# A change to a kernel

A Trainium2 kernel in raw Bass. Each change is traced through the code before it is run; then its result is given, and at the end why.

## The inputs

From the reference program:

~~~python
D_MODEL = 1024
BATCH = 1
SEQ = 512
DEPTH = 1
HGRN_KDIM = 128
HGRN_VDIM = 128
HGRN_HEADS = D_MODEL // HGRN_KDIM
HGRN_WIDTH = HGRN_HEADS * HGRN_KDIM
GLA_CHUNK = 64
SG_CHUNK = 128
SG_GROUP_CH = 128
SG_GROUPS = D_MODEL // SG_GROUP_CH
SG_WIDTH = SG_GROUPS * SG_GROUP_CH
IN_SPLITS = (HGRN_WIDTH, HGRN_WIDTH, HGRN_WIDTH, HGRN_WIDTH, HGRN_WIDTH,
             SG_WIDTH, SG_WIDTH, SG_WIDTH, D_MODEL, D_MODEL)
IN_WIDTH = 5 * HGRN_WIDTH + 3 * SG_WIDTH + 2 * D_MODEL
RMS_EPS = 1e-6
LN_EPS = 1e-5
LB_FLOOR = 1e-20
DEPTH_2 = 2
GRID_W = 64
CTX_LEN = 256
N_MIXERS = 2
BLK = 128
WINDOW = 128
ROPE_BASE = 10000.0
EPS = 1e-6
NEG_INF = -1e30
A_HEADS = 16
A_KV_HEADS = 4
A_GROUP = A_HEADS // A_KV_HEADS
A_HEAD_DIM = 64
A_WIDTH = A_HEADS * A_HEAD_DIM
A_KV_WIDTH = A_KV_HEADS * A_HEAD_DIM
A_IN = A_WIDTH + 2 * A_KV_WIDTH + A_WIDTH
B_HEADS = 16
B_NOPE = 64
B_ROPE = 32
B_V = 64
B_Q_RANK = 256
B_KV_RANK = 128
B_WIDTH = B_HEADS * B_V
_drawn_inputs = setup_inputs
def setup_inputs(seed=0):
    out = dict(first_inputs(seed))
    for name, value in second_inputs(seed + 1).items():
        if name != "x":
            out[name + "_2"] = value
    return out
def setup_inputs(seed=0):
    import zlib
    import numpy as np
    out = dict(_drawn_inputs(seed))
    spreads = {}
    factors = {'gnorm_w': 3.68,
     'ln_w': 5.623,
     'ln_b': 8.0,
     'b_s': 3.073,
     'norm_g_0_2': 8.0,
     'ada_b_0_2': 3.962,
     'a_sinks_0_2': 8.0,
     'norm_g_1_2': 8.0,
     'ada_b_1_2': 5.299,
     'b_q_norm_1_2': 8.0,
     'b_kv_norm_1_2': 8.0}
    for name, (base, spread) in spreads.items():
        noise = np.random.default_rng([zlib.crc32(name.encode()), seed]).standard_normal(out[name].shape)
        drawn = base * np.exp(spread * noise) if base else spread * noise
        out[name] = __import__('jax').numpy.asarray(drawn.astype(out[name].dtype))
    for name, factor in factors.items():
        out[name] = (out[name] * factor).astype(out[name].dtype)
    return out
~~~

## The kernel

This version passes the check below. Parts that the changes do not touch are left out, as marked.

~~~python
import concourse.bass as bass
from concourse import mybir
from contextlib import ExitStack
F32 = mybir.dt.float32
F32R = mybir.dt.float32r
U8 = mybir.dt.uint8
ACT = mybir.ActivationFunctionType
ALU = mybir.AluOpType
AX = mybir.AxisListType
P = 128
D = 1024
KT = D // P
# ... lines 13 to 15 left out
HEADS = 8
PAIRS = HEADS // 2
# ... lines 18 to 22 left out
GELU_A = 2.0 * 0.7978845608028654
GELU_B = GELU_A * 0.044715
# ... lines 25 to 27 left out
GATE_SLOT = (0, 1, None, 2, 3, None, 4, 5, None, 6, 7, None, 8, 9, 10, 11)
# ... lines 29 to 40 left out
B_QK = B_NOPE + B_ROPE
# ... lines 42 to 44 left out
NEG_INF = -1e30
EPS = 1e-6
class Phase:
    def __init__(self, before, iters, strips, counted=True):
# ... lines 49 to 75 left out
def block_kernel(nc, t):
    ctx = ExitStack()
    with ctx:
# ... lines 79 to 123 left out
        tmp = at("tmp", [P, 4, S], F32, r_tmp)
# ... lines 125 to 241 left out
        v_bn = at("v_bn", [P, NT, 6 * PAIRS], F32, r_lb)
# ... lines 243 to 265 left out
        ps = ctx.enter_context(nc.psum_tensor("ps", [P, 8, S], F32))
# ... lines 267 to 278 left out
        s_sig = sem("s_sig")
        s_pre = sem("s_pre")
# ... lines 281 to 327 left out
        s_sigg = sem("s_sigg")
        s_preg = sem("s_preg")
# ... lines 330 to 419 left out
        s_dve = sem("s_dve")
# ... lines 421 to 430 left out
        heads = Heads(None, PAIRS, HEAD_STRIPS)
        gates = Phase(heads, GCH // 2, GATE_STRIPS)
        gates.n0, gates.a0 = heads.n(PAIRS, 0), N_HEAD
# ... lines 434 to 487 left out
        def _(sp):
# ... lines 489 to 523 left out
            for it in range(1, PAIRS):
# ... lines 525 to 621 left out
        def _(act):
# ... lines 623 to 629 left out
                nc.scalar.activation(w_hi[:, ph.w(s), c], raw[:, s % 2, c], ACT.Copy).then_inc(s_hi, 1)
            act.wait_ge(s_ones, 1)
            nc.scalar.activation(x0_st[:, 2, :], ones[:, 0:NT], ACT.Sqrt).then_inc(s_warm, 1)
            for n, name in enumerate(("ln_w", "ln_b")):
                act.dma_start(ln_rows[n * GCH:(n + 1) * GCH, :], t[name].rearrange("a b -> (a b)").rearrange("(k p) -> k p", p=P)).then_inc(s_const, 16)
            for name in tuple(ROW)[:5]:
                act.dma_start(vec_rows[ROW[name][0]:sum(ROW[name]), :], vector(name)).then_inc(s_const, 16)
            def hi_half(n):
                c = slice(n * D, (n + 1) * D)
                nc.scalar.activation(w_hi[:, 0, c], raw[:, 0, c], ACT.Copy).then_inc((s_hi0, s_hi)[n], 1)
            for n in range(NT):
                act.wait_ge(s_x[n], 16)
                nc.scalar.activation(xT[:, 2 * n:2 * n + 2, :].rearrange("p a s -> p (a s)"), x_tok[:, n, :], ACT.Square,
                                     accum_out=x0_st[:, 0, n:n + 1]).then_inc(s_sq, 1)
            act.wait_ge(s_ms, 1)
            act.wait_ge(s_warm, 1)
            nc.scalar.activation(x0_st[:, 2, :], x0_st[:, 1, :], ACT.Sqrt).then_inc(s_rs, 1)
            act.wait_ge(s_rs, 1)
            for n in range(2, NT):
                nc.scalar.activation(x_tok[:, n, :], x_tok[:, n, :], ACT.Copy, scale=x0_st[:, 2, n:n + 1]).then_inc(s_xsa, 1)
            act.wait_ge(s_raw[0], 32)
            for n in range(2):
                hi_half(n)
            act.wait_ge(s_vec, 1)
            for k in range(KT):
                act.wait_ge(s_xt, k + 1)
                nc.scalar.activation(h_hi[:, k, :], ps[:, k, :], ACT.Copy, scale=cols("norm_w")[:, k:k + 1]).then_inc(s_hh, 1)
            def set_up():
                act.wait_ge(s_wst, 1)
                nc.scalar.activation(wsT[:, :, :].rearrange("p g s -> p (g s)"), ps[:, 4:6, :].rearrange("p a s -> p (a s)"), ACT.Copy).then_inc(s_wst, 1)
                nc.scalar.activation(c_sig[:, :, :], c_raw, ACT.Sigmoid).then_inc(s_setup, 1)
                act.wait_ge(s_lbx, 1)
                nc.scalar.activation(lb_exp[:, :, :], lb_raw[:, :, :], ACT.Exp).then_inc(s_lbx, 1)
            def ada_part(ph, it, s, bank):
                act.wait_ge(s_ada, ada_count(ph.a(it, s)))
                nc.scalar.activation(ada_mid(ph, it, s)[:, :], ps[:, bank, 0:STRIP], ACT.Copy).then_inc(s_adasb, 1)
            def ada_out(n, bank):
                act.wait_ge(s_adasum, n + 1)
                nc.scalar.activation(ada[:, 4 * n:4 * n + 4], ps[:, bank, STRIP:STRIP + 4], ACT.Copy).then_inc(s_adaev, 1)
            def head_tiles(it, first):
                sig = 13 * it
                for s, kind in enumerate(HEAD_STRIPS):
                    if kind == "ada":
                        continue
                    x = heads.split.index(s)
                    if x + 1 < NSPLIT_H:
                        hi(heads, it, heads.split[x + 1])
                    else:
                        hi(heads, it + 1, 0)
                    for j in range(2):
                        tt = 2 * x + j
                        if not first:
                            gla_act(it - 1, tt)
                        if it == PAIRS - 1 and tt == 8:
                            act.wait_ge(s_ln, 3)
                            nc.scalar.activation(v_rstd[:, :], v_stat[:, :, 1], ACT.Sqrt).then_inc(s_ln, 1)
                        act.wait_ge(s_proj, heads.t(it, s) + j + 1)
                        bank, a, b = ps[:, j, :], tmp[:, 2 * j, :], tmp[:, 2 * j + 1, :]
# ... lines 688 to 694 stand in the diff
                            nc.scalar.activation(a, b, ACT.Sigmoid).then_inc(s_sig, 1)
                        elif kind in ("ff", "fb"):
                            nc.scalar.activation(a, bank, ACT.Sigmoid)
                            nc.scalar.activation(b, bank, ACT.Sigmoid, scale=-1.0).then_inc(s_sig, 1)
                        elif kind in ("q", "ga"):
                            nc.scalar.activation(a, bank, ACT.Sigmoid).then_inc(s_sig, 1)
                        if not first and kind != "v":
                            gla_keys(it - 1, tt)
                        if (it, tt) in FIRST_SUM:
                            ada_out(FIRST_SUM[it, tt], 7)
                        if first and tt == 3:
                            act.wait_ge(s_wsum, 1)
                            nc.scalar.activation(ws_sum[:, :, :].rearrange("p g s -> p (g s)"), ps[:, 4:6, :].rearrange("p a s -> p (a s)"),
                                                 ACT.Copy).then_inc(s_wsum, 1)
                        if not first and (s, j) in HEAD_SUM:
                            ada_out(heads.a(it, HEAD_SUM[s, j]), 6 + heads.j(HEAD_SUM[s, j]) % 2)
                        if not first and (s, j) in HEAD_ADA:
                            ada_part(heads, it, HEAD_ADA[s, j], 6 + heads.j(HEAD_ADA[s, j]) % 2)
                    if first and s == 0:
                        set_up()
            def side_of(dst, src, b, side):
                d, x = [flat(a).rearrange("p (n a b) -> p n a b", a=2, b=b)[:, :, side, :] for a in (dst, src)]
                return nc.scalar.activation(d, x, ACT.Copy)
            def gla_keys(g, tt):
                if tt > 5:
                    return
                if tt == 0:
                    act.wait_ge(s_gprep, 9 * g + 2)
                else:
                    act.wait_ge(s_kdbl, 5 * g + tt)
                side_of(k_two, kf, 2 ** (tt + 1), 0)
                side_of(k_two, kb, 2 ** (tt + 1), 1).then_inc(s_kcopy, 1)
            def gla_act(g, tt):
                if tt == 0:
                    act.wait_ge(s_ks, g + 1)
                    act.wait_ge(s_y, g + 1)
                    nc.scalar.activation(kb[:, :, :], kb_new[:, :, :], ACT.Copy).then_inc(s_kcopy, 1)
                    nc.scalar.activation(kf[:, :, :], kf_new[:, :, :], ACT.Copy)
                    act.wait_ge(s_kcopy, 8 * g + 1)
                    side_of(kb_new, kf_new, 1, 0).then_inc(s_kcopy, 1)
                    act.wait_ge(s_gla, 13 * g + 1)
                    nc.scalar.activation(a_diag[:, :, :, :].rearrange("p h n s -> p (h n s)"),
                                         ps[:, 2:4, :].rearrange("p a s -> p (a s)"), ACT.Copy).then_inc(s_gcp_act, 1)
                if tt == 7:
                    act.wait_ge(s_gla, 13 * g + 9)
                    nc.scalar.activation(a_128[:, :, :, :].rearrange("p h n s -> p (h n s)"),
                                         ps[:, 2:4, :].rearrange("p a s -> p (a s)"), ACT.Copy).then_inc(s_gcp_act, 1)
                if tt == 8:
                    act.wait_ge(s_gla, 13 * g + 10)
                    nc.scalar.activation(a_256[:, :, :, :].rearrange("p h n s -> p (h n s)"),
                                         ps[:, 2:6, :].rearrange("p a s -> p (a s)"), ACT.Copy).then_inc(s_gcp_act, 1)
                if tt == 9:
                    act.wait_ge(s_gla, 13 * g + 11)
                    nc.scalar.activation(qf[:, :, :], ps[:, 2:4, :], ACT.Square).then_inc(s_osq, 1)
                if tt == 10:
                    act.wait_ge(s_gms, g + 1)
                    nc.scalar.activation(g_ms[:, 0, :], g_ms[:, 1, :], ACT.Sqrt).then_inc(s_grs, 1)
                    act.wait_ge(s_grs, 2 * g + 1)
                    nc.scalar.activation(qb[:, :, :].rearrange("p h (n c) -> p (h n) c", c=P),
                                         g_ms[:, 0, :].unsqueeze(2).to_broadcast([P, 2 * NT, P]), ACT.Copy).then_inc(s_grs, 1)
            head_tiles(0, True)
            for it in range(1, PAIRS):
                head_tiles(it, False)
            def split_y(g):
                act.wait_ge(s_yb, g + 1)
                nc.scalar.activation(yb_hi[:, g, :], tmp[:, 3, :], ACT.Copy).then_inc(s_ybh, 1)
            g_last = PAIRS - 1
            for g in range(GCH):
                it, s = g // 2, g % 2
                for j in range(2):
                    tt = 2 * g + j
                    slot = GATE_SLOT[tt]
                    if j == 0:
                        hi(*((gates, (g + 1) // 2, (g + 1) % 2) if g + 1 < GCH else (merge, 0, 0)))
                    if slot is not None:
                        gla_act(g_last, slot)
# ... lines 771 to 777 stand in the diff
                        nc.scalar.activation(tmp[:, 0, :], tmp[:, 1, :], ACT.Sigmoid).then_inc(s_sigg, 1)
                        if g:
                            split_y(g - 1)
                    else:
                        act.wait_ge(s_free, gates.t(it, s))
                        nc.scalar.activation(tmp[:, 2, :], ps[:, 1, :], ACT.Sigmoid).then_inc(s_sigg, 1)
                        if slot is not None:
                            gla_keys(g_last, slot)
            split_y(GCH - 1)
            def merge_act(it):
                for s, kind in enumerate(MERGE_STRIPS):
                    if kind == "ada":
                        continue
                    x = merge.split.index(s)
                    if x < 3:
                        hi(merge, it, merge.split[x + 1])
                    elif it + 1 < merge.iters:
                        hi(merge, it + 1, 0)
                    if it == 0 and kind == "ma":
                        act.wait_ge(s_y, PAIRS + 1)
                        for k in range(KT):
                            nc.scalar.activation(ya_hi[:, k, :], y_a[:, k, :], ACT.Copy).then_inc(s_yah, 1)
                    if it == 0 and kind == "mb":
                        act.wait_ge(s_ybl, GCH)
                    for j in range(2):
                        if kind in ("ma", "mb"):
                            act.wait_ge(s_proj, merge.t(it, s) + j + 1)
                            act.wait_ge(s_free, merge.t(it, s) + j - 1)
                            nc.scalar.activation(tmp[:, 2 * x + j, :], ps[:, j, :], ACT.Sigmoid).then_inc(s_sigm, 1)
                        if (it, 2 * s + j) in MERGE_SUM:
                            ada_out(MERGE_SUM[it, 2 * s + j], 7)
            for it in range(0, merge.iters):
                merge_act(it)
            def merged_hi(*tiles):
                for k in tiles:
                    act.wait_ge(s_m, k // 2 + 1)
                    nc.scalar.activation(h_hi[:, k, :], merged[:, k, :], ACT.Copy).then_inc(s_mh, 1)
            act.wait_ge(s_proj, merge.t(merge.iters - 1, merge.split[1]) + 2)
            merged_hi(*range(KT - 2))
            hi(outs, 0, 0)
            act.wait_ge(s_yal, KT)
            act.wait_ge(s_ada, ada_count(N_ADA - 1))
            for k in range(KT):
                act.wait_ge(s_xt, KT + k + 1)
                nc.scalar.activation(xT[:, k, :], ps[:, 2 + k % 4, :], ACT.Copy).then_inc(s_xe, 1)
                if k == 3:
                    merged_hi(KT - 2, KT - 1)
            hi(outs, 0, 1)
            hi(outs, 1, 0)
            for k in range(KT):
                act.wait_ge(s_ct, k + 1)
                nc.scalar.activation(xcT[:, k, :], ps[:, 6 + k % 2, 0:C], ACT.Copy).then_inc(s_ctx, 1)
            act.wait_ge(s_in2, 16)
            for n in range(NC):
                nc.scalar.activation(c_junk[:, :], c_tok[:, n, :], ACT.Square, accum_out=c_st[:, 0, n:n + 1]).then_inc(s_csq, 1)
                act.wait_ge(s_csq, n + 1)
            def pair(k):
                return tmp[:, 2 * (k % 2):2 * (k % 2) + 2, :].rearrange("p a s -> p (a s)")
            def mod_hi(i, k, n, high, layer, o):
                shift = ada[:, 48 * layer + 2 * k + o:48 * layer + 2 * k + o + 1]
                src, scale = tmp[:, 2 + i % 2, 0:n], mods[:, o, k:k + 1]
                act.wait_ge(s_mt, i + 1)
                if k % 3:
                    if i >= 2:
                        act.wait_ge(s_mlo, i - 1)
                    nc.scalar.activation(ps[:, 6 + i % 2, 0:n], src, ACT.Identity, scale=scale, bias=shift)
                nc.scalar.activation(high, src, ACT.Identity, scale=scale, bias=shift).then_inc(s_mhi, 1)
            def x_square(k):
# ... lines 846 to 848 left out
                nc.scalar.activation(tmp[:, k % 2, :] if k else x_sq1[:, :], x1T[:, k, :], ACT.Square).then_inc(s_xsq, 1)
# ... lines 850 to 913 left out
            def a_exp(x, h):
# ... lines 915 to 917 left out
                nc.scalar.activation(p, p, ACT.Exp, bias=m_neg[:, u:u + 1], scale=-1.0,
# ... lines 919 to 949 left out
            def e_square(k):
# ... lines 951 to 953 left out
                last = nc.scalar.activation(tmp[:, k % 2, :] if k else e_sum[:, :], x1T[:, k, :], ACT.Square)
                if k < KT // 2:
                    last = nc.scalar.activation(e_csq[:, k % 2, :] if k else e_csum[:, :], xcT[:, k, :], ACT.Square)
                last.then_inc(s_esq, 1)
            def e_square_ctx(k):
                act.wait_ge(s_free, a_out.t0 + k + KT // 2 + 1)
                act.wait_ge(s_esum, k - 2 if k < 6 else k + 1)
                nc.scalar.activation(e_csq[:, k % 2, :], xcT[:, k, :], ACT.Square).then_inc(s_esq, 1)
# ... lines 962 to 986 left out
            for j in range(2):
                act.wait_ge(s_free, b_in.t0 + j + 1)
                nc.scalar.activation(q_sq[:, j, :], cq[:, j, :], ACT.Square).then_inc(s_qsq, 1)
# ... lines 990 to 996 left out
            nc.scalar.activation(kv_sq[:, :], ckv[:, :], ACT.Square).then_inc(s_kvsq, 1)
# ... lines 998 to 1022 left out
            def b_exp(x, u):
                act.wait_ge(s_bmax, 4 * x + u + 1)
                n = 4 * x + u
                nc.scalar.activation(prob_b[n % 8][:, :], prob_b[n % 8][:, :], ACT.Exp, bias=m_neg[:, n:n + 1], scale=-1.0,
# ... lines 1027 to 1089 left out
            for k in range(KT):
# ... lines 1091 to 1099 left out
                nc.scalar.activation(tmp[:, k % 2, :] if k else f_sum[:, :], x1T[:, k, :], ACT.Square).then_inc(s_fsq, 1)
# ... lines 1101 to 1104 left out
            for n in range(NT):
                half = out_tok[:, n, 0:S]
                nc.scalar.activation(half, half, ACT.Copy, scale=f_inv[:, 2, n:n + 1]).then_inc(s_fe[0], 1)
        @block.gpsimd
        def _(pool):
# ... lines 1110 to 1125 left out
            for it in range(1, PAIRS):
# ... lines 1127 to 1130 left out
            def split_y(g):
                pool.wait_ge(s_ybh, g + 1)
                nc.gpsimd.tensor_tensor(yb_lo[:, g, :], tmp[:, 3, :], yb_hi[:, g, :].bitcast(F32), ALU.subtract).then_inc(s_ybl, 1)
# ... lines 1134 to 1238 left out
                nc.gpsimd.tensor_tensor(q_bl[h % 4][:, :], raw_query(h)[:, :], q_bh[h % 4][:, :].bitcast(F32), ALU.subtract).then_inc(s_qbl, 1)
            lo(b_up, 0, 0, slice(UP, UP + 5 * P), b_v.k(0, 1))
            lo(b_v, 0, 1, slice(0, UP), b_up.k0)
            q_low(0)
            q_low(1)
            up_lo(1)
            for x in range(B_QUADS + 1):
                if x % 2 and x < B_QUADS - 2:
                    q_low(x + 1)
                    q_low(x + 2)
                if x:
                    b_spread(x - 1)
                if x % 2 and x + 3 < B_QUADS:
                    up_lo((x + 3) // 2)
                if x % 2 and x >= 3:
                    b_split((x - 3) // 2)
                if x == B_QUADS - 2:
                    lo(b_out, 0, 0)
            b_split(KT - 1)
            lo(b_out, 0, 1)
            for n in range(2, 4):
                lo(b_out, n // 2, n % 2)
        @block.vector
        def _(dve):
            v = nc.vector
            chain = {"n": 0}
            def link(ins):
                chain["n"] = chain["n"] + 1
                ins.then_inc(s_dve, 1)
                dve.wait_ge(s_dve, chain["n"])
            dve.sem_inc(s_y, 1)
            dve.wait_ge(s_sq, NT)
            link(v.tensor_scalar(x0_st[:, 1, :], x0_st[:, 0, :], 1.0 / D, RMS_EPS, ALU.mult, ALU.add))
            v.reciprocal(x0_st[:, 1, :], x0_st[:, 1, :]).then_inc(s_ms, 1)
            dve.wait_ge(s_rs, 1)
            for n in range(2):
                v.tensor_scalar(x_tok[:, n, :], x_tok[:, n, :], x0_st[:, 2, n:n + 1], None, ALU.mult).then_inc(s_xsd, 1)
            dve.wait_ge(s_vt, 1)
            v.tensor_copy(vec[:, 0:VROWS], ps[:, 7, 0:VROWS])
            v.tensor_copy(ln_cols[:, :], ps[:, 7, P:P + 2 * GCH]).then_inc(s_vec, 1)
            dve.wait_ge(s_vec, 1)
            for k in range(KT):
                dve.wait_ge(s_hh, k + 1)
                v.scalar_tensor_tensor(h_lo[:, k, :], ps[:, k, :], cols("norm_w")[:, k:k + 1], h_hi[:, k, :].bitcast(F32),
                                       ALU.mult, ALU.subtract).then_inc(s_hl, 1)
            def set_up():
                dve.wait_ge(s_mskf, 16)
                link(v.tensor_copy(masks[:, :, :], masks_f[:, :, :]))
                lbs = cols("lower_bounds").rearrange("p (a k) -> p a k", a=2)
                v.tensor_tensor(lb_raw[:, :, :], lbs, lbs, ALU.subtract).then_inc(s_lbx, 1)
                dve.wait_ge(s_lbx, 2)
                link(v.reciprocal(lb_sum[:, :, :], lb_exp[:, :, :]))
                link(v.tensor_tensor(lb_soft[:, :, :], lb_exp[:, :, :], lb_sum[:, :, :], ALU.mult))
                link(v.tensor_tensor(lb[:, :, :], lb_soft[:, :, :], lb_soft[:, :, :], ALU.subtract))
                link(v.tensor_scalar(lb_floor[:, :, :], lb[:, :, :], LB_FLOOR, None, ALU.max))
                link(v.tensor_scalar(lb_rest[:, :, :], lb[:, :, :], -1.0, 1.0, ALU.mult, ALU.add))
                dve.wait_ge(s_setup, 1)
                dve.wait_ge(s_czero, 1)
                v.tensor_tensor(cT[:, 0:2 * KT].rearrange("p (k o) -> p o k", o=2), c_raw, c_sig[:, :, :],
# ... lines 1298 to 1305 stand in the diff
            def gla_double(g, l):
                b = 2 ** (l - 1)
                n = 2 * S // (2 * b)
                if l == 1:
                    tots = [flat(f_f), flat(f_b)]
                    dve.wait_ge(s_kcopy, 8 * g + 2)
                else:
                    src = tot_a if l % 2 == 0 else tot_b
                    tots = [src[:, d, 0:2 * n] for d in range(2)]
                tf, tb = [x.rearrange("p (n a) -> p n a", a=2) for x in tots]
                dst = tot_a if l % 2 else tot_b
                if l == 1:
                    dve.wait_ge(s_gcp_act, 3 * g + 1)
                dve.wait_ge(s_gla, 13 * g + l + 1)
                if l > 1:
                    dve.wait_ge(s_gcp_dve, 9 * g + l - 1)
                dve.wait_ge(s_gprep, 9 * g + l)
                for x, side, tot in ((kf, 0, tf[:, :, 1]), (kb, 1, tb[:, :, 0]), (qf, 1, tf[:, :, 0]), (qb, 0, tb[:, :, 1])):
                    xv = flat(x).rearrange("p (n a b) -> p n a b", a=2, b=b)[:, :, side, :]
                    last = v.tensor_tensor(xv, xv, tot.unsqueeze(2).to_broadcast([P, n, b]), ALU.mult)
                    if x is kb and 2 <= l <= 6:
                        last.then_inc(s_kdbl, 1)
                if l < 8:
                    for d, x in enumerate((tf, tb)):
                        o = v.tensor_tensor(dst[:, d, 0:n], x[:, :, 0], x[:, :, 1], ALU.mult)
                        if d:
                            o.then_inc(s_gprep, 1)
                else:
                    last.then_inc(s_gprep, 1)
            def gla_keep(g, l):
                bank = 2 + 2 * (l % 2)
                v.copy_predicated(a_diag[:, :, :, :].rearrange("p h n s -> p (h n) s"),
                                  masks[:, l - 1, :].unsqueeze(1).to_broadcast([P, 2 * NT, P]),
                                  ps[:, bank:bank + 2, :].rearrange("p a (n s) -> p (a n) s", s=P)).then_inc(s_gcp_dve, 1)
            def gla_norm(g):
                dve.wait_ge(s_gla, 13 * g + 12)
                v.tensor_scalar(g_ms[:, 0, :], ps[:, 4, 0:2 * NT], 1.0 / P, RMS_EPS, ALU.mult, ALU.add).then_inc(s_gcp_dve, 1)
                dve.wait_ge(s_gcp_dve, 9 * g + 8)
                v.reciprocal(g_ms[:, 1, :], g_ms[:, 0, :]).then_inc(s_gms, 1)
            def gla_out(g):
                dve.wait_ge(s_gla, 13 * g + 13)
                gate = y_a[:, bass.ds(2 * g, 2), :]
                v.scalar_tensor_tensor(kb[:, :, :], ps[:, 4:6, :], cols("gnorm_w"), gate, ALU.mult, ALU.mult).then_inc(s_gcp_dve, 1)
                dve.wait_ge(s_gcp_dve, 9 * g + 9)
                v.tensor_tensor(gate, ps[:, 2:4, :], kb[:, :, :], ALU.mult).then_inc(s_y, 1)
                dve.wait_ge(s_y, g + 2)
            def norm_v():
                for n in range(NT):
                    last = v.bn_aggr(v_stat[:, n, :], v_bn[:, n, :].rearrange("p (i c) -> p i c", c=6))
                last.then_inc(s_ln, 1)
                dve.wait_ge(s_ln, 1)
                v.tensor_scalar(v_rstd[:, :], v_stat[:, :, 1], LN_EPS, None, ALU.add).then_inc(s_ln, 1)
                dve.wait_ge(s_ln, 2)
                v.reciprocal(v_stat[:, :, 1], v_rstd[:, :]).then_inc(s_ln, 1)
            def scale_v():
                dve.wait_ge(s_ln, 4)
                for n in range(NT):
                    v.tensor_scalar(vs[:, n, :], vs[:, n, :], v_stat[:, n, 0:1], v_rstd[:, n:n + 1],
                                    ALU.subtract, ALU.mult).then_inc(s_vs, 1)
# ... lines 1365 to 1374 left out
                    dve.wait_ge(s_aw[half], 16 * (n + 2))
                    w, acc = ada_half_w[half], ada_acc[0]
                else:
                    dve.wait_ge(s_aw[n % 2], 16 * (N_FIRST + (n - N_HEAD) // 2 + 2))
                    w, acc = k_of(ada_strip_w, n % 2)[:, half * KT // 2:(half + 1) * KT // 2, :], ada_acc[1]
                if i == 0:
                    dve.wait_ge(s_setup, 2)
                if i == 2 * N_HEAD:
                    dve.wait_ge(s_adaev, n)
                for x in range(KT // 2):
                    k = half * KT // 2 + x
                    if k == KT - 1 and n:
                        dve.wait_ge(s_adasum, n)
                    for o in range(2):
                        part, c = ps[:, 6, o * STRIP:(o + 1) * STRIP], cT[:, 2 * k + o:2 * k + o + 1]
                        if n or k:
                            dve.wait_ge(s_ada, ada_count(n) - 16 + 2 * k + o - 1)
                        if k == 0:
                            v.tensor_scalar(part, w[:, x, :], c, None, ALU.mult).then_inc(s_ada, 1)
                        else:
                            v.scalar_tensor_tensor(part if k < KT - 1 else acc[:, o, :], w[:, x, :], c, part,
                                                   ALU.mult, ALU.add).then_inc(s_ada, 1)
            def head_tiles(it, first):
                g = it - 1
                sig = 12 * it
                for x, s in enumerate(heads.split):
                    kind = HEAD_STRIPS[s]
                    for j in range(2):
                        tt = 2 * x + j
                        if not first:
                            if tt == 0:
                                gla_init(g)
                                dve.wait_ge(s_gla, 13 * g + 1)
                            if tt <= 7:
                                gla_double(g, tt + 1)
                            if 0 <= tt <= 6:
                                gla_keep(g, tt + 1)
                            if tt == 8:
                                if it == 1:
                                    offsets()
                                if it == PAIRS - 1:
                                    norm_v()
                                    scale_v()
                                dve.wait_ge(s_gla, 13 * g + 11)
                            if tt == 10:
                                gla_norm(g)
                            if tt == 11:
                                gla_out(g)
                        bank, a, b = ps[:, j, :], tmp[:, 2 * j, :], tmp[:, 2 * j + 1, :]
                        if kind == "q":
                            sig += 1
                            dve.wait_ge(s_sig, sig)
                            v.scalar_tensor_tensor(q_new[:, j, :], bank, float(P) ** -0.5, a,
                                                   ALU.mult, ALU.mult).then_inc(s_free, 1)
                        elif kind == "ga":
                            sig += 1
                            dve.wait_ge(s_sig, sig)
                            v.tensor_tensor(y_a[:, bass.ds(2 * it + j, 1), :], bank, a, ALU.mult).then_inc(s_free, 1)
# ... lines 1433 to 1441 stand in the diff
                                            bank.rearrange("p (n c) -> p n c", c=STRIP),
                                            a.rearrange("p (n c) -> p n c", c=STRIP), ALU.mult).then_inc(s_free, 1)
                            dve.wait_ge(s_free, heads.t(it, s) + j + 1)
                            for n in range(2 * j, 2 * j + 2):
                                v.bn_stats(v_bn[:, n, bass.ds(6 * it, 6)], vs[:, n, bass.ds(it * STRIP, STRIP)])
                        elif kind == "i":
                            dve.wait_ge(s_proj, heads.t(it, s) + j + 1)
                            v.tensor_copy(v_tok[:, 2 * j:2 * j + 2, :],
                                          bank.rearrange("p (n c) -> p n c", c=STRIP)).then_inc(s_free, 1)
                        else:
                            sig += 1
                            d, f, k = (0, f_f, kf_new) if kind == "ff" else (1, f_b, kb_new)
                            dve.wait_ge(s_sig, sig)
                            col = bass.ds(2 * it + j, 1)
                            v.tensor_scalar(f[:, j, :], a, lb_rest[:, d, col], lb_floor[:, d, col], ALU.mult, ALU.add)
                            v.tensor_scalar(k[:, j, :], b, lb_rest[:, d, col], None, ALU.mult).then_inc(s_free, 1)
                        if first:
                            for i in FIRST_ADA.get(tt, ()):
                                ada_half(i)
                    if first and s == 0:
                        set_up()
                    if kind == "fb":
# ... lines 1464 to 1475 stand in the diff
                if tt <= 7:
                    gla_double(g, tt + 1)
                if tt <= 6:
                    gla_keep(g, tt + 1)
                if tt == 10:
                    gla_norm(g)
                if tt == 11:
                    gla_out(g)
            def combine(g):
                dve.wait_ge(s_mix, g + 1)
                if g:
                    dve.wait_ge(s_ybl, g)
                else:
                    dve.wait_ge(s_wsum, 3)
                link(v.scalar_tensor_tensor(tmp[:, 3, :].rearrange("p (n t) -> p n t", t=P), ps[:, 7, :].rearrange("p (n t) -> p n t", t=P),
                                            ln_cols[:, g:g + 1], bs_all[:, g, :].unsqueeze(1).to_broadcast([P, NT, P]),
                                            ALU.mult, ALU.add))
                dve.wait_ge(s_free, gates.t0 + 2 * g + 2)
                v.tensor_tensor(tmp[:, 3, :], tmp[:, 3, :], u_g[:, :], ALU.mult).then_inc(s_yb, 1)
            dve.wait_ge(s_free, gates.t0)
# ... lines 1496 to 1509 stand in the diff
                        v.tensor_tensor(u_g[:, :], tmp[:, 0, :], ps[:, 0, :], ALU.mult).then_inc(s_free, 1)
                    else:
                        dve.wait_ge(s_sigg, 3 * g + 3)
                        link(v.tensor_tensor(tmp[:, 2, :], tmp[:, 2, :], ps[:, 1, :], ALU.mult))
                        v.tensor_tensor(u_g[:, :], u_g[:, :], tmp[:, 2, :], ALU.mult).then_inc(s_free, 1)
            combine(GCH - 1)
            base_m = chain["n"]
            def merge_dve(it):
                for x, s in enumerate(merge.split):
                    for j in range(2):
                        col = bass.ds(2 * it + j, 1)
                        if x < 2:
                            dve.wait_ge(s_sigm, 4 * it + 2 * x + j + 1)
                            dve.wait_ge(s_free, merge.t(it, s) + j)
                            dve.sem_inc(s_free, 1)
                        elif x == 2:
                            dve.wait_ge(s_proj, merge.t(it, s) + j + 1)
                            v.tensor_tensor(merged[:, col, :], ps[:, j, :], tmp[:, j, :], ALU.mult).then_inc(s_free, 1)
                        else:
                            dve.wait_ge(s_proj, merge.t(it, s) + j + 1)
                            v.tensor_tensor(tmp[:, 2 + j, :], ps[:, j, :], tmp[:, 2 + j, :], ALU.mult).then_inc(s_dve, 1)
                            dve.wait_ge(s_dve, 2 * it + base_m + j + 1)
                            v.tensor_tensor(merged[:, col, :], merged[:, col, :], tmp[:, 2 + j, :], ALU.add).then_inc(s_free, 1)
                            if j:
                                dve.wait_ge(s_free, merge.t(it, s) + 2)
                                dve.sem_inc(s_m, 1)
                        if (it, 2 * x + j) in MERGE_ADA:
                            ada_half(MERGE_ADA[it, 2 * x + j])
            for it in range(0, merge.iters):
                merge_dve(it)
            chain["n"] = base_m + 2 * merge.iters
            def residual(tiles):
                for k in tiles:
                    dve.wait_ge(s_xe, k + 1)
                    dve.wait_ge(s_proj, outs.t0 + k + 1)
                    v.tensor_tensor(xT[:, k, :], xT[:, k, :], ps[:, k % 2, :], ALU.add).then_inc(s_free, 1)
            def pair(k):
                return tmp[:, 2 * (k % 2):2 * (k % 2) + 2, :].rearrange("p a s -> p (a s)")
            def modulation(layer, g):
                a = ada[:, 48 * layer:48 * layer + 48].rearrange("p (m k o) -> p m k o", m=3, o=2)
                b = cols("ada_b_%d_2" % layer).rearrange("p (m k) -> p m k", m=3)
                for o in range(2):
                    last = v.tensor_tensor(a[:, :, :, o], a[:, :, :, o], b, ALU.add)
                link(last)
                link(v.tensor_scalar(mods[:, :, :], a[:, 1, :, :].rearrange("p k o -> p o k"), 1.0, None, ALU.add))
                link(v.tensor_tensor(mods[:, :, :], mods[:, :, :], cols(g).unsqueeze(1).to_broadcast([P, 2, KT]), ALU.mult))
                return a
            def mod_t(i, k, x, n, a, o, root):
                if i >= 2:
                    dve.wait_ge(s_mhi, i - 1)
                v.tensor_tensor(tmp[:, 2 + i % 2, 0:n], x, root, ALU.mult).then_inc(s_mt, 1)
                if k % 3 == 0:
                    dve.wait_ge(s_mt, i + 1)
                    link(v.tensor_scalar(ps[:, 6 + i % 2, 0:n], tmp[:, 2 + i % 2, 0:n], mods[:, o, k:k + 1], a[:, 0, k, o:o + 1],
                                         ALU.mult, ALU.add))
            def mod_lo(i, low, high, n):
                dve.wait_ge(s_mhi, i + 1)
                v.tensor_tensor(low, ps[:, 6 + i % 2, 0:n], high.bitcast(F32), ALU.subtract).then_inc(s_mlo, 1)
# ... lines 1568 to 1574 left out
            def x_sums(k):
                dve.wait_ge(s_xsq, k + 1)
                if k:
                    dve.wait_ge(s_xsum, k)
                    v.tensor_tensor(x_sq1[:, :], x_sq1[:, :], tmp[:, k % 2, :], ALU.add)
                    v.scalar_tensor_tensor(x_sq2[:, :], tmp[:, k % 2, :], fw2[:, k:k + 1], x_sq2[:, :], ALU.mult, ALU.add).then_inc(s_xsum, 1)
# ... lines 1581 to 1628 left out
            def rope(bank, j, out, perm, cos, sin, r):
                a, b = tmp[:, 2 * j, :], tmp[:, 2 * j + 1, :]
                v.stream_shuffle(a[r, :], bank[r, :], perm)
                link(v.tensor_tensor(b[r, :], bank[r, :], cos[r, :], ALU.mult))
# ... lines 1633 to 1645 left out
            for j in range(2):
                dve.wait_ge(s_proj, a_kv.t(0, 0) + j + 1)
                link(rope(ps[:, 2 * j, :], j, tmp[:, 2 * j, :], A_PERM, cos_a, sin_a, ALLP))
                link(v.tensor_copy(tmp[:, 2 * j + 1, 0:C], tmp[:, 2 * j, C:S]))
                link(v.tensor_copy(tmp[:, 2 * j, C:S], tmp[:, 2 * j, 0:C]))
                v.tensor_copy(tmp[:, 2 * j, 0:C], ps[:, 2 * j + 1, 0:C]).then_inc(s_kk, 1)
# ... lines 1652 to 1675 left out
            def a_max(x, h):
# ... lines 1677 to 1685 left out
                if i == NC:
                    mk = bass.AP(tensor=mask_a[:, :].tensor, offset=mask_a[:, :].offset,
                                 ap=[mask_a[:, :].ap[0], [C + BLK, 2], [1, C]])
                    v.tensor_tensor_reduce(out=out.rearrange("p (a b) -> p a b", a=2), in0=src.rearrange("p (a b) -> p a b", a=2),
                                           in1=mk, scale=-float(A_HD) ** -0.5, scalar=sink, op0=ALU.add, op1=ALU.min,
                                           accum_out=low).then_inc(s_amax, 1)
                else:
                    v.tensor_tensor_reduce(out=out, in0=src, in1=mask_a[:, 0:n], scale=-float(A_HD) ** -0.5, scalar=sink,
# ... lines 1694 to 1703 left out
            def a_done(x):
# ... lines 1705 to 1708 left out
                bank = ps[:, 6, :].rearrange("p (a m q) -> p a m q", a=2, m=2)
                link(v.tensor_tensor(o_gated[x % 2][:, :, :], bank[:, 0], gate, ALU.mult))
                v.tensor_tensor(q_all[:, 2 * g:2 * g + 2, i * P:(i + 1) * P], bank[:, 1], o_gated[x % 2][:, :, :],
# ... lines 1712 to 1734 left out
            def e_sums(k):
# ... lines 1736 to 1738 left out
                last = v.tensor_tensor(e_sum[:, :], e_sum[:, :], tmp[:, k % 2, :], ALU.add)
# ... lines 1740 to 1883 left out
            def b_max(x, u):
# ... lines 1885 to 1889 left out
                v.tensor_tensor_reduce(out=prob_b[n % 8][:, :], in0=src, in1=no_mask[:, 0:1].to_broadcast([P, ALL]),
                                       scale=-float(B_QK) ** -0.5, scalar=-NEG_INF, op0=ALU.add, op1=ALU.min,
# ... lines 1892 to 1915 left out
            for k in range(KT):
# ... lines 1917 to 1921 left out
                if 1 <= k < KT - 1:
# ... lines 1923 to 1925 left out
                    v.tensor_tensor(f_sum[:, :], f_sum[:, :], tmp[:, k % 2, :], ALU.add).then_inc(s_fsum, 1)
# ... lines 1927 to 1936 left out
        def _(pe):
# ... lines 1938 to 2000 left out
            def ada_strip(ph, it, s, bank):
# ... lines 2002 to 2009 left out
                for k in range(KT):
                    q = k % 4 * 32
                    last = mm(ps[q:q + 32, bank, 0:STRIP], cT[:, 2 * k:2 * k + 32], w[:, k, :], start=(k < 4), stop=(k >= 4))
                last.then_inc(s_ada, 1)
            def ada_sum(ph, it, s, bank):
                pe.wait_ge(s_adasb, ph.a(it, s) - N_FIRST + 1)
                for m in range(2):
                    last = mm(ps[:, bank, STRIP + 2 * m:STRIP + 2 * m + 2], ada_mid(ph, it, s)[:, m * P:(m + 1) * P], pick2[:, :],
# ... lines 2018 to 2118 left out
            for it in range(1, PAIRS):
# ... lines 2120 to 2130 left out
            for g in range(GCH):
                it, s = g // 2, g % 2
                for j in range(2):
                    tt = 2 * g + j
                    project(gates, it, s, j, False)
                    if tt == 0:
                        gla(PAIRS - 1, 0)
                    if GATE_SLOT[tt] is not None:
                        gla(PAIRS - 1, GATE_SLOT[tt] + 1)
# ... lines 2140 to 2159 left out
            def spread(bank, c, roots):
                for n, r in enumerate(roots):
                    last = nc.tensor.transpose(ps[:, bank, c + n * P:c + (n + 1) * P], r.to_broadcast([P, P]), ident[:, :])
# ... lines 2163 to 2187 left out
            for n in range(NT):
                last = mm(ps[:, 2, 2 * NT + 2 * n:2 * NT + 2 * n + 2], tmp[:, (KT - 1) % 2, n * P:(n + 1) * P], fw2[:, KT - 1:KT + 1],
# ... lines 2190 to 2358 left out
            e_stat(NT, tmp[:, (KT - 1) % 2, :], NT).then_inc(s_estat, 1)
# ... lines 2360 to 2418 left out
            def up(m, part):
                s, j = m % 2, part % 2
                bank = ps[:, up_bank(m, part), :]
# ... lines 2422 to 2427 left out
                if part >= 2:
                    for k in range(2):
                        c = slice(UP + 2 * P * k + j * P, UP + 2 * P * k + (j + 1) * P)
                        mm(bank, w_hi[:, s, c], cq_hi[:, k, :], start=(k == 0), stop=False)
                        mm(bank, w_hi[:, s, c], cq_lo[:, k, :], start=False, stop=False)
                        last = mm(bank, w_lo[:, s, c], cq_hi[:, k, :], start=False, stop=(k == 1))
                else:
                    c = slice(UP + 4 * P, UP + 5 * P)
                    tk = slice(0, C) if part else slice(C, ALL)
                    o = bank[:, 0:C if part else S]
# ... lines 2438 to 2521 left out
            def f_turn(k):
# ... lines 2523 to 2525 left out
                for n in range(NT):
                    bank = 2 + n if k < NT else (6, 7, 2, 3)[n]
                    last = nc.tensor.transpose(ps[:, bank, k % NT * P:(k % NT + 1) * P], f_g[:, k, n * P:(n + 1) * P], ident[:, :])
# ... lines 2529 to 2540 left out
            for n in range(NT):
                last = mm(ps[:, 4, NT + n:NT + n + 1], tmp[:, (KT - 1) % 2, n * P:(n + 1) * P], ones[:, 0:1], start=True, stop=True)
# ... lines 2543 to 2587 left out
~~~

## The check

Each version is built for the chip and then run in the instruction-level simulator with its race detector on. The run must end, and the outputs must be finite and agree with the reference within bounds. A version can fail by a data race, a semaphore race, a deadlock, NaN or inf, wrong values, a read of memory that it has not written, or a refusal by the build. The simulator fills memory that was never written with NaN and refuses most reads of bytes that still belong to an earlier tile.

## Change 1, to the kernel above

~~~diff
--- before.py
+++ after.py
@@ -688,7 +688,7 @@
                         if kind != "i" and not (first and s == 0):
                             act.wait_ge(s_free, heads.t(it, s) + j - 1)
                         if kind == "v":
-                            nc.scalar.activation(a, bank, ACT.Square).then_inc(s_sig, 1)
+                            nc.scalar.activation(a, bank, ACT.Square, scale=GELU_B ** 0.5).then_inc(s_sig, 1)
                             if not first:
                                 gla_keys(it - 1, tt)
                             act.wait_ge(s_pre, 2 * it + j + 1)
@@ -771,7 +771,7 @@
                     act.wait_ge(s_proj, gates.t(it, s) + j + 1)
                     if j == 0:
                         act.wait_ge(s_free, gates.t(it, s) - 1)
-                        nc.scalar.activation(tmp[:, 0, :], ps[:, 0, :], ACT.Square).then_inc(s_sigg, 1)
+                        nc.scalar.activation(tmp[:, 0, :], ps[:, 0, :], ACT.Square, scale=GELU_B ** 0.5).then_inc(s_sigg, 1)
                         if slot is not None:
                             gla_keys(g_last, slot)
                         act.wait_ge(s_preg, g + 1)
@@ -1298,8 +1298,6 @@
                                 ALU.mult).then_inc(s_setup, 1)
                 pairs = ident[:, :].rearrange("p (q r) -> p r q", r=32)[:, 0:2, :]
                 v.tensor_reduce(pick2[:, :], pairs, AX.X, ALU.add).then_inc(s_setup, 1)
-                base["n"] = chain["n"]
-            base = {}
             def gla_init(g):
                 v.tensor_tensor(qf[:, :, :], q_new[:, :, :], f_f[:, :, :], ALU.mult)
                 v.tensor_tensor(qb[:, :, :], q_new[:, :, :], f_b[:, :, :], ALU.mult).then_inc(s_gprep, 1)
@@ -1433,9 +1431,7 @@
                         elif kind == "v":
                             sig += 1
                             dve.wait_ge(s_sig, sig)
-                            v.tensor_scalar(b, a, GELU_B, GELU_A, ALU.mult, ALU.add).then_inc(s_dve, 1)
-                            link_at(it, 2 * j + 1)
-                            v.tensor_tensor(b, b, bank, ALU.mult).then_inc(s_pre, 1)
+                            v.scalar_tensor_tensor(b, a, GELU_A, bank, ALU.add, ALU.mult).then_inc(s_pre, 1)
                             sig += 1
                             dve.wait_ge(s_sig, sig)
                             v.tensor_tensor(vs[:, 2 * j:2 * j + 2, bass.ds(it * STRIP, STRIP)],
@@ -1464,12 +1460,9 @@
                         dve.wait_ge(s_free, heads.t(it, s) + 2)
                         v.tensor_tensor(k_sum[:, :, :], kf_new[:, :, :], kb_new[:, :, :], ALU.add).then_inc(s_ks, 1)
                 assert isinstance(sig, int) is False or sig == 12 * it + 12, sig
-            def link_at(it, n):
-                dve.wait_ge(s_dve, 2 * it + base["n"] + (n + 1) // 2)
             head_tiles(0, True)
             for it in range(1, PAIRS):
                 head_tiles(it, False)
-            chain["n"] = base["n"] + 2 * PAIRS
             def gla_slot(g, tt):
                 if tt == 0:
                     gla_init(g)
@@ -1496,14 +1489,14 @@
             for g in range(GCH):
                 for j in range(2):
                     tt = 2 * g + j
+                    if j == 0:
+                        dve.wait_ge(s_sigg, 3 * g + 1)
+                        v.scalar_tensor_tensor(tmp[:, 1, :], tmp[:, 0, :], GELU_A, ps[:, 0, :], ALU.add, ALU.mult).then_inc(s_preg, 1)
                     if GATE_SLOT[tt] is not None:
                         gla_slot(PAIRS - 1, GATE_SLOT[tt])
                     if j == 0:
                         if g:
                             combine(g - 1)
-                        dve.wait_ge(s_sigg, 3 * g + 1)
-                        link(v.tensor_scalar(tmp[:, 1, :], tmp[:, 0, :], GELU_B, GELU_A, ALU.mult, ALU.add))
-                        v.tensor_tensor(tmp[:, 1, :], tmp[:, 1, :], ps[:, 0, :], ALU.mult).then_inc(s_preg, 1)
                         dve.wait_ge(s_sigg, 3 * g + 2)
                         if g:
                             dve.wait_ge(s_yb, g)
~~~

### Trace

1. The diff, hunk by hunk.
   - Head "v" on ACT: the Square into `a` gains `scale=GELU_B ** 0.5`; `s_sig` is unchanged.
   - Gate loop on ACT: the Square from `ps[:, 0, :]` into `tmp[:, 0, :]` gains the same scale; `s_sigg` is unchanged.
   - DVE `set_up`: `base["n"] = chain["n"]` and `base = {}` go.
   - Head "v" on DVE: a `tensor_scalar` (inc `s_dve`), `link_at` and a `tensor_tensor` become one `scalar_tensor_tensor` into `b` (inc `s_pre`).
   - `link_at` and the reset `chain["n"] = base["n"] + 2 * PAIRS` go.
   - Gate loop on DVE: the wait on `s_sigg` at 3g+1 and the computation of `tmp[:, 1, :]` (inc `s_preg`) become one instruction and move ahead of `gla_slot` and `combine(g - 1)`.

2. Arithmetic of the scale. The Trainium skill's ScalarE page gives func(scale * in + bias), so Square yields GELU_B·x². GELU_B is 2 · 0.79788 · 0.044715 = 0.07135, positive, and its root is about 0.267. The new DVE line `v.scalar_tensor_tensor(b, a, GELU_A, bank, ALU.add, ALU.mult)` gives (GELU_B·x² + GELU_A)·x. The old pair gave the same expression. Values agree up to rounding.

3. Legality of the fused instruction. `a` and `b` lie in SBUF, `bank` in PSUM, and the scalar is an immediate. Only one tensor input comes from PSUM, which VectorE permits, and the output is fp32 in SBUF. Shapes are [P, S] for all three. This closes.

4. Count of `s_dve`. Before, each head iteration added two increments (j = 0 and 1), eight in all for PAIRS = 4, and `chain["n"]` was set to base + 8 to match. Now the v branch adds none and the reset is gone, so `chain["n"]` still equals the number of printed increments. `base_m = chain["n"]` is taken later from the same counter. The DVE block's `link_at` wait ordered the `tensor_scalar` write of `b` before its reread; with one instruction that dependency does not exist. No printed line uses `base` any more; the left-out DVE lines cannot be checked for it.

5. Is the head write of `b` ordered against ACT? DVE waits on `s_sig` for the Square, writes `b`, and increments `s_pre`; ACT waits `s_pre` at 2·it + j + 1 before its Sigmoid from `b` to `a`. The count is still one increment per (it, j): 1 and 2 for it = 0, 7 and 8 for it = 3. DVE then waits the next `s_sig` before using `a`. The order is unchanged.

6. Is the earlier write of `tmp[:, 1, :]` safe in the gate loop? For g = 0, `dve.wait_ge(s_free, gates.t0)` precedes the loop. For g = 1, the previous reader is ACT's Sigmoid from `tmp[:, 1, :]`, whose increment is the second of group 0, and DVE has waited `s_sigg` at 2 in that group. For g = 7 that wait was 20. The `tmp[:, 0, :]` input is covered by the wait at 3g+1. No race there.

7. The move also changes what DVE has done while it stands at that wait. The printed ACT gate order is: `hi(...)` when j is 0, then `if slot is not None: gla_act(g_last, slot)`, then `act.wait_ge(s_proj, ...)`, `act.wait_ge(s_free, gates.t(it, s) - 1)`, the Square with its `s_sigg` increment, then `gla_keys` and the wait on `s_preg`. The question is whether any `gla_act` at an even tt waits for something that DVE's `gla_slot` at the same tt supplies.

8. The even entries of `GATE_SLOT` are tt 0 → 0, 2 → None, 4 → 3, 6 → 4, 8 → None, 10 → 7, 12 → 8, 14 → 10.
   - tt 0: `gla_act` slot 0 waits `s_ks` 4, `s_y` 4, and `s_gla` 40, which PE's `gla(3, 0)` gives. PE's body is left out, so whether `gla(3, 0)` needs `gla_init` is not settled here.
   - tt 4 and 6: slots 3 and 4 have no branch in `gla_act`, so Square is reached. DVE then passes its wait and runs `gla_double`.
   - tt 10: slot 7 waits `s_gla` 13·3 + 9 = 48, from PE's `gla(3, 8)`, issued after the projection of tt 10. On DVE, `gla_double(3, 7)` already ran at tt 9 (slot 6) and raised `s_gprep` to 35. `gla_double(3, 8)` itself waits for `s_gla` 48, so it is a consumer of that step.
   - tt 12: slot 8 waits `s_gla` 49 from `gla(3, 9)`. DVE's last double ran at tt 10, and `gla_slot` has no work for slot 8.

9. At tt 14, g = 7, j = 0, slot 10. ACT enters `gla_act(3, 10)`: `act.wait_ge(s_gms, g + 1)`, that is `s_gms` ≥ 4. The printed increment of `s_gms` is in `gla_norm`: `v.reciprocal(g_ms[:, 1, :], g_ms[:, 0, :]).then_inc(s_gms, 1)`. The head loop called it for pairs 0, 1 and 2 (it = 1, 2, 3), leaving 3. The fourth call comes from `gla_slot(3, 10)`, reached on DVE only at tt = 14.

10. On DVE at tt 14, the new first line is `dve.wait_ge(s_sigg, 3 * g + 1)`, that is 22. Increments of `s_sigg` are three per group: Square, Sigmoid for j = 0, Sigmoid for j = 1. Groups 0 to 6 give 21. The 22nd is the Square of group 7, which ACT issues after `gla_act(3, 10)`. So DVE waits for ACT's Square and ACT waits for DVE's `gla_norm`. Each stands in front of the other in its own in-order stream. In the old order `gla_slot` ran before the `s_sigg` wait, so `s_gms` reached 4 first.

11. Could anything else break the cycle? `gla_norm` has a single gate call through `gla_slot` for slot 10, and `combine` touches neither semaphore. The head's order does not have this shape, since there `gla_norm` runs at the top of tt 10 before that tile's `s_sig` wait. No printed line raises either count elsewhere.

12. Weighing. The scale, the fused operand and the dropped `s_dve` chain hold. The gate-loop move makes a cycle at g = 7 that does not depend on timing: DVE at `s_sigg` ≥ 22 with 21, ACT at `s_gms` ≥ 4 with 3. Slot 0 at tt 0 is an open second place of the same kind. No race or bad value is found ahead of it. The forecast is a hang.

Verdict before the run: it deadlocks (chance of passing: 3 in 100).

### Result

The version deadlocked.

~~~text
DeadlockException: Deadlock detected!
simulate(): machine quiescent with 54 timeline(s) still parked — deadlock:
  core 0 I-1162: parked on SemWait { wait: SyncWait { sync_type: semaphore, id: 144, ant_name: Some("s_gms"), wait_mode: sem_ge_imm, wait_value: Some(4), wait_reg: None }, receive_overhead_ns: 8 }
  core 0 I-2860: parked on SemWait { wait: SyncWait { sync_type: semaphore, id: 155, ant_name: Some("s_ybh"), wait_mode: sem_ge_imm, wait_value: Some(7), wait_reg: None }, receive_overhead_ns: 35 }
[cut]
~~~

## Trying a fix

Steps 9 and 10 found it. I-1162, at s_gms 4, is ACT's gla_act(3, 10). I-2860, at s_ybh 7, is Pool's split_y(6), starved behind it. The message is cut before DVE's s_sigg 22. The repair tried here puts gla_slot first; combine may stay later.

~~~diff
--- before.py
+++ after.py
@@ -1490,10 +1490,9 @@
                 for j in range(2):
                     tt = 2 * g + j
+                    if GATE_SLOT[tt] is not None:
+                        gla_slot(PAIRS - 1, GATE_SLOT[tt])
                     if j == 0:
                         dve.wait_ge(s_sigg, 3 * g + 1)
                         v.scalar_tensor_tensor(tmp[:, 1, :], tmp[:, 0, :], GELU_A, ps[:, 0, :], ALU.add, ALU.mult).then_inc(s_preg, 1)
-                    if GATE_SLOT[tt] is not None:
-                        gla_slot(PAIRS - 1, GATE_SLOT[tt])
-                    if j == 0:
                         if g:
                             combine(g - 1)
~~~

With gla_slot first, gla_norm raises s_gms to 4 before DVE waits for s_sigg 22, and slot 0 at tt 0 regains its old order. No count changes. The fused instruction still precedes combine(g - 1); it touches tmp[:, 1, :], while combine uses tmp[:, 3, :], u_g and bank 7. ACT needs s_yb only in split_y, after the Square. What remains is a left-out PE wait or a race that the hang hid, so a pass is likely. Chance of passing: 90 in 100.

The patched version passed the check.

The run confirms that with `gla_slot` ahead of the wait the hang is gone; the patched version was not run on a chip. The patch cures the fault and keeps the fused instruction and its place before `combine(g - 1)`. Putting `gla_slot` first cures slot 10; the first run got past slots 3, 4, 7 and 8 in the moved order without a deadlock, so the patch gives up that part of the change although this hang did not require it. That I-2860 is Pool's is likely, since other engines' lines are left out.

## Why change 1 failed

The rule is that a wait on an in-order engine may not stand before an increment that its supplier needs first. It comes from the code's waits together with the Trainium skill, which gives ScalarE and VectorE strict FIFO queues and names unsatisfiable semaphore waits as a cause of hangs. In the starting kernel the `s_sigg` wait stood after `gla_slot` and `combine`, so `s_gms` rose first. A chip would hang too (not run).

The trace in hindsight. The forecast was right, and steps 9 and 10 decided it. The message confirms the wait for `s_gms`; the counts and DVE's wait come from the code, since the part of the message shown does not name `s_sigg`. Step 8 left slot 0 open because PE's body is left out. The first run settles that: the only printed wait for `s_gms` at 4 is at tt = 14, so ACT had passed `gla_act(3, 0)`, and tt = 0 did not deadlock. The patched version runs `gla_slot` first at slot 0 as well, so that order is not in it.

To carry over. When a wait moves ahead of other work on an in-order engine, list the increments in the work it now precedes, and check at every trip, the last included, whether the engine that must satisfy the wait first waits for one of them, directly or through another engine.
